# A change to a kernel

A Trainium2 kernel in Tile. Each change is traced through the code before it is run; then its result is given, and at the end why.

## The inputs

From the reference program:

~~~python
D_MODEL = 1024
BATCH = 1
SEQ = 256
DEPTH = 2
CHUNK = 64
Q_BLOCK = 128
N_MIXERS = 2
EPS = 1e-6
MLA_HEADS = 16
MLA_NOPE = 64
MLA_ROPE = 32
MLA_V = 64
MLA_Q_LORA = 384
MLA_KV_LORA = 256
MLA_IN = MLA_Q_LORA + MLA_KV_LORA + MLA_ROPE
ROPE_THETA = 10000.0
SSM_EXPAND = 2
D_INNER = SSM_EXPAND * D_MODEL
SSM_HEADDIM = 64
SSM_HEADS = D_INNER // SSM_HEADDIM
SSM_GROUPS = 4
SSM_HPG = SSM_HEADS // SSM_GROUPS
SSM_STATE = 128
SSM_CONV = 4
SSM_CHUNK = CHUNK
CONV_DIM = D_INNER + 2 * SSM_GROUPS * SSM_STATE
SSM_IN = D_INNER + CONV_DIM + SSM_HEADS
D_FF = 2816
N_EXPERTS = 8
TOP_K = 2
D_EXPERT = 2816
kernel_name = "hybrid_mla_mamba2_moe_adaln_stream"
~~~

The reference program's inputs, by name, type and shape:

~~~text
x: float32 [1, 256, 1024]
c: float32 [1, 1024]
positions: int32 [1, 256]
ada_w: float32 [2, 1024, 6144]
ada_b: float32 [2, 6144]
norm_g: float32 [2, 2, 1024]
mla_w_in: float32 [1, 1024, 672]
mla_q_norm: float32 [1, 384]
mla_kv_norm: float32 [1, 256]
mla_w_uq: float32 [1, 384, 1536]
mla_w_ukv: float32 [1, 256, 2048]
mla_w_out: float32 [1, 1024, 1024]
ssm_w_in: float32 [1, 1024, 5152]
ssm_conv_w: float32 [1, 4, 3072]
ssm_conv_b: float32 [1, 3072]
ssm_dt_bias: float32 [1, 32]
ssm_a_log: float32 [1, 32]
ssm_d: float32 [1, 32]
ssm_norm: float32 [1, 2048]
ssm_w_out: float32 [1, 2048, 1024]
ffn_w_gate: float32 [1, 1024, 2816]
ffn_w_up: float32 [1, 1024, 2816]
ffn_w_down: float32 [1, 2816, 1024]
moe_w_router: float32 [1, 1024, 8]
moe_w_gate: float32 [1, 8, 1024, 2816]
moe_w_up: float32 [1, 8, 1024, 2816]
moe_w_down: float32 [1, 8, 2816, 1024]
final_norm: float32 [1024]
~~~

## The kernel

This version passes the check below. Parts that the changes do not touch are left out, as marked.

~~~python
import math
from contextlib import ExitStack
import numpy as np
import concourse.bass as bass
import concourse.tile as tile
from concourse import mybir
from concourse.bass import ds
from concourse._compat import with_exitstack
F32 = mybir.dt.float32
F32R = mybir.dt.float32r
I32 = mybir.dt.int32
U32 = mybir.dt.uint32
AF = mybir.ActivationFunctionType
ALU = mybir.AluOpType
AX = mybir.AxisListType
PSUM = bass.MemoryType.PSUM
P = 128
S = 256
D = 1024
DC = D // P
EPS = 1e-6
NH, NOPE, ROPE, VD = 16, 64, 32, 64
QL, KVL = 384, 256
DFF = 2816
DI = 2048
SH, SHD, SG, SN = 32, 64, 4, 128
HPG = SH // SG
NE = 8
# ... lines 29 to 31 left out
C_ID, C_V, C_U, C_IOTA, C_FREQ, C_SIGN = 0, 128, 256, 384, 512, 513
NCONST = 514
# ... lines 34 to 45 left out
def rows(ap, n, off=0):
    return bass.AP(tensor=ap.tensor, offset=ap.offset + off, ap=[[P, n], [1, P]])
def bcast(ap, n, off=0, parts=P):
    return bass.AP(tensor=ap.tensor, offset=ap.offset + off, ap=[[0, parts], [1, n]])
@with_exitstack
def body(ctx: ExitStack, tc, x, c, positions, ada_w, ada_b, norm_g,
# ... lines 52 to 57 left out
    V, A, PE, G, SP = nc.vector, nc.scalar, nc.tensor, nc.gpsimd, nc.sync
    def mark(name, ap):
        if dbg is not None and name in dbg:
            SP.dma_start(dbg[name], ap)
# ... lines 62 to 81 stand in the diff
    def load(ap, k):
        n = ap.shape[1]
        t = raw(k * n).rearrange("p (k n) -> p k n", k=k)
        SP.dma_start(t, ap.rearrange("(k p) n -> p k n", p=P))
        return t
    def load8(ap):
        return [load(ap[h * 512:(h + 1) * 512, :], 4) for h in range(2)]
    def hilo(n):
        hi = hlp.tile([P, 1024], F32R, tag="whi", name="whi")
        lo = hlp.tile([P, 1024], F32R, tag="wlo", name="wlo")
        return hi[:, :n], lo[:, :n]
    def split(hi, lo, src):
        A.copy(hi, src)
        V.tensor_sub(lo, src, hi)
    def parts(w):
        k, n = w.shape[1], w.shape[2]
        step = min(k, 1024 // n)
        res = []
        for k0 in range(0, k, step):
            hi, lo = hilo(step * n)
            hi = hi.rearrange("p (k n) -> p k n", k=step)
            lo = lo.rearrange("p (k n) -> p k n", k=step)
            split(hi, lo, w[:, k0:k0 + step, :])
            res += [(hi[:, i, :], lo[:, i, :]) for i in range(step)]
        return res
    def unit8(w, c0, n):
# ... lines 108 to 149 stand in the diff
            V.scalar_tensor_tensor(acc, w[k // 4][:, k % 4, :], cond[:, k:k + 1], acc, op0=ALU.mult, op1=ALU.add)
        if keep is not None:
            return
        ps = pt()
        for m in range(4):
            PE.matmul(ps[:, m:m + 1], acc[:, m * P:(m + 1) * P], ones[:, 0:1], start=True, stop=True)
        V.tensor_add(mod[:, i, 4 * u:4 * u + 4], ps[:, :4], vecT[:, 0, 48 * i + 4 * u:48 * i + 4 * u + 4])
    gsc = pd.tile([P, 2, 2, DC], F32, name="gsc")
    def make_gsc(i, t):
        sc = mod[:, i, 24 * t + 8:24 * t + 16]
        g = vecT[:, 0, 96 + 16 * i + 8 * t:96 + 16 * i + 8 * t + 8]
        V.scalar_tensor_tensor(gsc[:, i, t, :], sc, 1.0, g, op0=ALU.add, op1=ALU.mult)
    hT_hi = pd.tile([P, DC, S], F32R, name="hT_hi")
    hT_lo = pd.tile([P, DC, S], F32R, name="hT_lo")
    def rstd_of(src, nch, scale):
        ps = pt()
        for k in range(nch):
            sq = nrm.tile([P, S], F32, tag="sq", name="sq")
            A.activation(sq, src(k), AF.Square)
            PE.matmul(ps[:, :S], ones, sq, start=(k == 0), stop=(k == nch - 1))
        r = nrm.tile([P, S], F32, tag="rstd", name="rstd")
# ... lines 171 to 215 stand in the diff
        V.tensor_scalar(kk, kk, MAGIC, None, op0=ALU.add)
        V.tensor_scalar(kk, kk, MAGIC, None, op0=ALU.subtract)
        pieces, rest = [], 2 * math.pi
        for bits in (5, 17, 26, None):
# ... lines 220 to 228 left out
        A.activation(ct, kk, AF.Sin, bias=halfpi, scale=-1.0)
        mark("ct", ct)
        mark("st", st)
        qT = mp.tile([98, NH, S], F32, name="qT")
        kT = mp.tile([98, NH, S], F32, name="kT")
# ... lines 234 to 236 left out
        G.memset(qT[96:97, :, 0:64], 1.0)
        G.memset(kT[96:98], 0.0)
        G.memset(kT[96:98, :, 192:256], NEG)
        G.memset(kT[96:97, :, 192:256], 0.0)
# ... lines 241 to 279 stand in the diff
            for k in range(n):
                g = vecT[:, 2, g0 + k:g0 + k + 1]
# ... lines 282 to 319 stand in the diff
        for part in range(2):
            ws = []
            for k in range(2):
                hi, lo = hilo(1024)
                split(hi.rearrange("p (h n) -> p h n", h=NH), lo.rearrange("p (h n) -> p h n", h=NH),
                      wh[k][:, :, part * 64:part * 64 + 64])
# ... lines 326 to 332 stand in the diff
                    V.tensor_copy(kT[0:64, 2 * t + 1, :], ps[64:128, :S])
# ... lines 334 to 358 stand in the diff
                V.reduce_max(mx[:, 0:1], sc[:, 0:128], axis=AX.X)
                V.reduce_max(mx[:, 1:2], sc[:, 128:384], axis=AX.X)
                V.tensor_scalar(mx, mx, -ATT_SCALE, None, op0=ALU.mult)
                pe = mw.tile([P, 384], F32, tag="pe", name="pe", bufs=3)
# ... lines 363 to 374 left out
                A.copy(pT, tp[:, :384])
                r0 = h2 * 64
                vs = slice(h * 64, h * 64 + 64)
                PE.matmul(ops[r0:r0 + 64, 0:128], v_sb[:, 0, vs], pT[:, 0:128], start=True, stop=True)
# ... lines 379 to 404 stand in the diff
            wg = load8(ffn_w_gate[0, :, s * 512:s * 512 + n])
            wu = load8(ffn_w_up[0, :, s * 512:s * 512 + n])
# ... lines 407 to 424 stand in the diff
        def ffn_down(s, ahi, alo, nch):
            last = s == nsl - 1
            for u in range(nch // 2):
                r0 = s * 512 + u * 256
                ws = parts(load(ffn_w_down[0, r0:r0 + 256, :], 2))
                for m in range(DC):
                    sl = slice(m * 128, (m + 1) * 128)
                    for k in range(2):
                        kk = 2 * u + k
                        mm3(yps[m // 2][:, (m % 2) * S:(m % 2 + 1) * S],
# ... lines 435 to 451 stand in the diff
        for k in range(DC):
            resid(yps[k // 2][:, (k % 2) * S:(k % 2 + 1) * S], k, 0, 1)
    mark("x2", xT)
    if stop == "ffn":
        return
    with ExitStack() as lctx:
# ... lines 458 to 469 left out
        dcol = sp1.tile([P, 16], F32, name="dcol")
# ... lines 471 to 476 left out
        V.tensor_copy(vr, cst[:, C_V:C_V + P])
        onesr = sp1.tile([P, P], F32R, name="onesr")
        V.tensor_copy(onesr, ones)
        umask = cst[:, C_U:C_U + P]
# ... lines 481 to 489 stand in the diff
        z = sp2.tile([32, S], F32, name="z")
        w = sp2.tile([32, S], F32, name="w")
        q = sp2.tile([32, S], F32, name="q")
        V.tensor_scalar(xb, ps[:32, :S], hcol[:, 0:1], None, op0=ALU.add)
        V.scalar_tensor_tensor(e, xb, -1.0, xb, op0=ALU.mult, op1=ALU.max)
        A.activation(e, e, AF.Exp, scale=-1.0)
        V.tensor_scalar(z, e, 2.0, None, op0=ALU.add)
# ... lines 497 to 502 left out
        V.scalar_tensor_tensor(q, q, 1.0, z, op0=ALU.add, op1=ALU.mult)
        V.tensor_scalar(xb, xb, 0.0, None, op0=ALU.max)
# ... lines 505 to 513 left out
        da_lo = sp1.tile([P, 2, SH], F32R, name="da_lo")
        split(da_hi, da_lo, dt_tok[:, :, 32:64])
        tail = sp1.tile([P, SH], F32, name="tail")
        tp = pt()
# ... lines 518 to 532 stand in the diff
            A.activation(t, ps, AF.Identity, bias=vecT[:, 1, 96 + ch:97 + ch], scale=cw(3))
            for j in range(1, 4):
                V.scalar_tensor_tensor(t[:, j:], ps[:, :S - j], cw(3 - j), t[:, j:],
                                       op0=ALU.mult, op1=ALU.add)
# ... lines 537 to 544 stand in the diff
        cb1 = sp1.tile([P, SG, P], F32, name="cb1")
        for g in range(SG):
            ps = pt()
            PE.matmul(ps[:, 0:256], bT[:, g, 0:128], cmT[:, g, :], start=True, stop=True)
            PE.matmul(ps[:, 256:384], bT[:, g, 128:256], cmT[:, g, 128:256], start=True, stop=True)
            V.tensor_mul(cb0[:, g, 0:128], ps[:, 0:128], umask)
            A.copy(cb0[:, g, 128:256], ps[:, 128:256])
# ... lines 552 to 562 stand in the diff
                for t in range(4):
                    PE.transpose(ps[:, t * P:(t + 1) * P], xg[:, t, j * P:(j + 1) * P], ident)
                V.tensor_tensor(xdt[:, j, :].rearrange("p (h d) -> p h d", h=HPG),
# ... lines 566 to 572 stand in the diff
            for q in range(2):
                h0 = HPG * g + 4 * q
                for j in range(2):
                    rs = []
# ... lines 577 to 587 left out
                    if j == 1:
                        ps = pt()
                        PE.matmul(ps, onesr, rs[0], start=True, stop=False)
                        PE.matmul(ps, onesr, rs[1], start=False, stop=True)
                        for i in range(4):
                            A.activation(m0[:, 4 * q + i, 128:256], ps[:, i * P:(i + 1) * P], AF.Exp,
                                         bias=tail[:, h0 + i:h0 + i + 1])
# ... lines 595 to 614 stand in the diff
            for t in range(4):
# ... lines 616 to 639 stand in the diff
    if stop == "ssm":
        return
    ep = scoped(ctx, "moe", 1, "left")
    rctx = dctx.enter_context(ExitStack())
    er = scoped(rctx, "router")
    x_tok = ep.tile([P, 2, D], F32, name="x_tok")
    wrt = er.tile([P, DC, NE], F32, name="wrt")
    SP.dma_start(wrt, moe_w_router[0].rearrange("(k p) n -> p k n", p=P))
# ... lines 648 to 684 stand in the diff
    V.tensor_copy(lgT, ps[:NE, :S])
    lg = er.tile([P, 2, NE], F32, name="lg")
    ps = pt()
    for j in range(2):
# ... lines 689 to 694 stand in the diff
    wts = er.tile([P, 2, 4], F32, name="wts")
    m12 = er.tile([P, 2, 2, NE], F32, name="m12")
    sel = ep.tile([P, 2, NE], F32, name="sel")
    gates = ep.tile([P, 2, NE], F32, name="gates")
# ... lines 699 to 718 left out
    ps = pt()
    PE.matmul(ps[:, 0:NE], umask, sel[:, 0, :], start=True, stop=True)
    PE.matmul(ps[:, NE:2 * NE], umask, sel[:, 1, :], start=True, stop=False)
    PE.matmul(ps[:, NE:2 * NE], ones, sel[:, 0, :], start=False, stop=True)
# ... lines 723 to 738 stand in the diff
    def gather(sel2, n):
        hi = ew.tile([P, 2, DC, P], F32R, tag="xe_hi", name="xe_hi")
        lo = ew.tile([P, 2, DC, P], F32R, tag="xe_lo", name="xe_lo")
        for cc in range(DC):
# ... lines 743 to 751 left out
    class Expert:
# ... lines 753 to 756 left out
        def prep(self):
# ... lines 758 to 762 left out
            A.copy(self.pT, ps[:, :S])
            self.gs = ew.tile([P, 1], F32, tag="gs", name="gs")
            self.gcol(self.gs, ps[:, S:S + 2 * NE].rearrange("p (z e) -> p z e", z=2))
# ... lines 766 to 772 stand in the diff
                for k in range(2):
                    kk = 2 * u + k
                    self.acc3(banks, n, self.xhi[:, kk, :], self.xlo[:, kk, :], *ws[k],
# ... lines 776 to 778 left out
        def acc3(banks, n, ahi, alo, whi, wlo, first, last):
            for a, w, f, l in ((ahi, whi, first, False), (ahi, wlo, False, False), (alo, whi, False, last)):
                for b in range((n + 511) // 512):
                    m = min(512, n - 512 * b)
                    PE.matmul(banks[b][:, :m], a, w[:, b * 512:b * 512 + m], start=f, stop=l)
        def silu(self, s):
            n = SL[s][1]
            self.sg = ew.tile([P, 1024], F32, tag="sg", name="sg")
# ... lines 787 to 789 left out
        def mul(self, s):
            n = SL[s][1]
            for b, bank in enumerate(self.acc["u", s]):
                m = min(512, n - 512 * b)
                sl = slice(b * 512, b * 512 + m)
                V.tensor_mul(self.sg[:, sl], self.sg[:, sl], bank[:, :m])
# ... lines 796 to 821 stand in the diff
            yhi = ew.tile([P, D], F32R, tag="yhi", name="yhi", bufs=1)
            ylo = ew.tile([P, D], F32R, tag="ylo", name="ylo", bufs=1)
            for nh in range(2):
                sl = slice(nh * 512, (nh + 1) * 512)
# ... lines 826 to 834 left out
    prev = None
    psel = None
    for e in range(NE):
        if e % 2 == 0:
            psel = ew.tile([P, 2, 2, P], F32R, tag="psel", name="psel")
# ... lines 840 to 845 stand in the diff
                    xe[0][:, i], xe[1][:, i])
        ex.stream("g", 0)
        ex.silu(0)
# ... lines 849 to 868 left out
        prev = ex
# ... lines 870 to 876 left out
        V.tensor_scalar(pos2, pos, float(P), None, op0=ALU.subtract)
# ... lines 878 to 911 left out
        ot = ew.tile([P, D], F32, tag="sg", name="ot")
# ... lines 913 to 923 left out
def kernel(**inputs):
# ... lines 925 to 929 left out
    for name, a in given:
        arrays[f"in_{name}_dram"] = a
        args.append(nc.dram_tensor(f"in_{name}_dram", a.shape, mybir.dt.from_np(a.dtype),
                                   kind="ExternalInput").ap())
    args.append(nc.dram_tensor("out_0_dram", (1, S, D), F32, kind="ExternalOutput").ap())
# ... lines 935 to 938 left out
~~~

## The check

Each version is built for the chip and then run in the instruction-level simulator with its race detector on. The run must end, and the outputs must be finite and agree with the reference within bounds. A version can fail by a data race, a semaphore race, a deadlock, NaN or inf, wrong values, a read of memory that it has not written, or a refusal by the build. The simulator fills memory that was never written with NaN and refuses most reads of bytes that still belong to an earlier tile. Tile gives a tile its slot at its first write; tiles of one tag take their slots in the order in which the code first writes them, while other ready work may be reordered; a deadlock over slots is found when the kernel is built.

## Change 1, to the kernel above

~~~diff
--- before.py
+++ after.py
@@ -62,20 +62,16 @@
     per = ctx.enter_context(tc.tile_pool(name="per", bufs=1, side="left"))
     rawp = ctx.enter_context(tc.tile_pool(name="rawp", bufs=8, side="left"))
     hlp = ctx.enter_context(tc.tile_pool(name="hlp", bufs=4, side="left"))
+    xctx = ctx.enter_context(ExitStack())
+    px = xctx.enter_context(tc.tile_pool(name="px", bufs=1, side="right"))
     dctx = ctx.enter_context(ExitStack())
     pd = dctx.enter_context(tc.tile_pool(name="pd", bufs=1, side="right"))
     nrm = dctx.enter_context(tc.tile_pool(name="nrm", bufs=2, side="right"))
     def scoped(ectx, name, bufs=1, side="right"):
         return ectx.enter_context(tc.tile_pool(name=name, bufs=bufs, side=side, reuse_waits="tile"))
-    psA = ctx.enter_context(tc.tile_pool(name="psA", bufs=4, space=PSUM))
-    psB = ctx.enter_context(tc.tile_pool(name="psB", bufs=2, space=PSUM))
-    psT = ctx.enter_context(tc.tile_pool(name="psT", bufs=2, space=PSUM))
-    def pa():
-        return psA.tile([P, 512], F32, tag="pa", name="pa")
-    def pb():
-        return psB.tile([P, 512], F32, tag="pb", name="pb")
+    psum = ctx.enter_context(tc.tile_pool(name="psum", bufs=8, space=PSUM))
     def pt():
-        return psT.tile([P, 512], F32, tag="pt", name="pt")
+        return psum.tile([P, 512], F32, tag="pt", name="pt")
     def raw(n):
         t = rawp.tile([P, 2048], F32, tag="raw", name="raw")
         return t[:, :n]
@@ -108,42 +104,30 @@
         return parts(w[0][:, :, c0:c0 + n]) + parts(w[1][:, :, c0:c0 + n])
     def cols(ws, sl):
         return [(hi[:, sl], lo[:, sl]) for hi, lo in ws]
-    cst = per.tile([P, NCONST], F32, name="cst")
-    SP.dma_start(cst, consts)
-    xctx = ExitStack()
-    x_in = scoped(xctx, "xin").tile([P, 2, D], F32, name="x_in")
-    SP.dma_start(x_in, x[0].rearrange("(j p) d -> p j d", p=P))
     cT = pd.tile([P, DC], F32, name="cT")
     SP.dma_start(cT, c.rearrange("o (k p) -> p (o k)", p=P))
-    vecs = pd.tile([P, 3, P], F32, name="vecs")
-    SP.dma_start(vecs[0:96, 0, :], rows(ada_b, 96))
-    SP.dma_start(vecs[96:128, 0, :], rows(norm_g, 32))
-    ident = cst[:, C_ID:C_ID + P]
+    cond = pd.tile([P, DC], F32, name="cond")
+    A.activation(cond, cT, AF.Silu)
     ones = per.tile([P, P], F32, name="ones")
+    g2row = per.tile([P, D], F32, name="g2row")
     V.memset(ones, 1.0)
     eps_t = per.tile([P, 1], F32, name="eps_t")
     V.memset(eps_t, EPS)
     halfpi = per.tile([P, 1], F32, name="halfpi")
     V.memset(halfpi, math.pi / 2)
-    cond = pd.tile([P, DC], F32, name="cond")
-    A.activation(cond, cT, AF.Silu)
-    xT = pd.tile([P, DC, S], F32, name="xT")
-    for q in range(4):
-        ps = pt()
-        for i in range(4):
-            cc, j = 2 * q + i // 2, i % 2
-            PE.transpose(ps[:, i * P:(i + 1) * P], x_in[:, j, cc * P:(cc + 1) * P], ident)
-        V.tensor_copy(xT[:, 2 * q:2 * q + 2, :], ps.rearrange("p (a s) -> p a s", a=2))
-    xctx.close()
+    cst = per.tile([P, NCONST], F32, name="cst")
+    ident = cst[:, C_ID:C_ID + P]
+    vecs = pd.tile([P, 3, P], F32, name="vecs")
     vecT = pd.tile([P, 3, P], F32, name="vecT")
     mod = pd.tile([P, 2, 48], F32, name="mod")
     def vec_block(b, n):
         ps = pt()
         PE.transpose(ps[:, :n], vecs[:n, b, :], ident[:n, :n])
         V.tensor_copy(vecT[:, b, :n], ps[:, :n])
-    vec_block(0, 128)
-    def ada_unit(i, u, keep=None):
+    def ada_unit(i, u, keep=None, between=None):
         w = load8(ada_w[i, :, u * 512:(u + 1) * 512])
+        if between is not None:
+            between()
         acc = nrm.tile([P, 512], F32, tag="acc", name="acc") if keep is None else keep
         V.tensor_scalar(acc, w[0][:, 0, :], cond[:, 0:1], None, op0=ALU.mult)
         for k in range(1, DC):
@@ -171,45 +155,66 @@
         A.activation(r, ps[:, :S], AF.Sqrt, bias=eps_t, scale=scale)
         V.reciprocal(r, r)
         return r
-    def normmod(i, t, full=None):
+    def normmod(i, t):
         r = rstd_of(lambda k: xT[:, k, :], DC, 1.0 / D)
         for k in range(DC):
             g, sh = gsc[:, i, t, k:k + 1], mod[:, i, 24 * t + k:24 * t + k + 1]
             tt = nrm.tile([P, S], F32, tag="tt", name="tt")
-            V.tensor_mul(tt, xT[:, k, :], r)
-            if full is None:
-                hh = nrm.tile([P, S], F32, tag="hh", name="hh")
-            else:
-                hh = full[:, k, :]
-            A.activation(hT_hi[:, k, :], tt, AF.Identity, bias=sh, scale=g)
-            V.tensor_scalar(hh, tt, g, sh, op0=ALU.mult, op1=ALU.add)
-            V.tensor_sub(hT_lo[:, k, :], hh, hT_hi[:, k, :])
+            V.scalar_tensor_tensor(tt, xT[:, k, :], g, r, op0=ALU.mult, op1=ALU.mult)
+            A.activation(hT_hi[:, k, :], tt, AF.Identity, bias=sh)
+            V.scalar_tensor_tensor(hT_lo[:, k, :], tt, sh, hT_hi[:, k, :], op0=ALU.add, op1=ALU.subtract)
     def mm3(ps, pairs, first=True, last=True, skip=False):
         n = len(pairs)
         for i, ((whi, wlo), (ahi, alo)) in enumerate(pairs):
             PE.matmul(ps, whi, ahi, start=(first and i == 0), stop=False, skip_group_check=skip)
             PE.matmul(ps, whi, alo, start=False, stop=False, skip_group_check=skip)
             PE.matmul(ps, wlo, ahi, start=False, stop=(last and i == n - 1), skip_group_check=skip)
+    def kouter(regions, act):
+        n = len(act)
+        for k in range(n):
+            for ps, first, ws, sl in regions:
+                mm3(ps, [((ws[k][0][:, sl], ws[k][1][:, sl]), act[k])], first=first and k == 0,
+                    last=k == n - 1, skip=True)
+    def halves(ps, ws):
+        return [(ps[:, t * S:(t + 1) * S], t == 0, ws, slice(t * 128, (t + 1) * 128)) for t in range(2)]
     def resid(ps, k, i, t):
         V.scalar_tensor_tensor(xT[:, k, :], ps, mod[:, i, 24 * t + 16 + k:24 * t + 17 + k], xT[:, k, :],
                                op0=ALU.mult, op1=ALU.add)
-    for u in range(4):
-        ada_unit(0, u)
+    xT = px.tile([P, DC, S], F32, name="xT")
+    with ExitStack() as ictx:
+        x_in = scoped(ictx, "xin").tile([P, 2, D], F32, name="x_in")
+        def x_load():
+            SP.dma_start(x_in, x[0].rearrange("(j p) d -> p j d", p=P))
+            SP.dma_start(cst, consts)
+        def vec_load():
+            SP.dma_start(vecs[0:96, 0, :], rows(ada_b, 96))
+            SP.dma_start(vecs[96:128, 0, :], rows(norm_g, 32))
+            SP.dma_start(vecs[0:3, 2, :], rows(mla_q_norm, 3))
+            SP.dma_start(vecs[3:5, 2, :], rows(mla_kv_norm, 2))
+            SP.dma_start(vecs[5:21, 2, :], rows(ssm_norm, 16))
+            vec_block(0, 128)
+            vec_block(2, 21)
+        ada_unit(0, 0, between=vec_load)
+        ada_unit(0, 1, between=x_load)
+        for q in range(4):
+            ps = pt()
+            for i in range(4):
+                cc, j = 2 * q + i // 2, i % 2
+                PE.transpose(ps[:, i * P:(i + 1) * P], x_in[:, j, cc * P:(cc + 1) * P], ident)
+            A.copy(xT[:, 2 * q:2 * q + 2, :], ps.rearrange("p (a s) -> p a s", a=2))
+        ada_unit(0, 2)
+        ada_unit(0, 3)
     make_gsc(0, 0)
     with ExitStack() as lctx:
         mp = scoped(lctx, "mla")
         pctx = lctx.enter_context(ExitStack())
         mi = scoped(pctx, "mlap")
-        SP.dma_start(vecs[0:3, 2, :], rows(mla_q_norm, 3))
-        SP.dma_start(vecs[3:5, 2, :], rows(mla_kv_norm, 2))
-        SP.dma_start(vecs[5:21, 2, :], rows(ssm_norm, 16))
         pos_i = nrm.tile([P, S], I32, tag="sq", name="pos_i")
         SP.dma_start(pos_i, bcast(positions, S))
-        vec_block(2, 21)
         ct = mp.tile([P, S], F32, name="ct")
         st = mp.tile([P, S], F32, name="st")
         ang = nrm.tile([P, S], F32, tag="tt", name="ang")
-        kk = nrm.tile([P, S], F32, tag="hh", name="kk")
+        kk = nrm.tile([P, S], F32, tag="rstd", name="kk")
         V.tensor_copy(ang, pos_i)
         V.tensor_scalar(ang, ang, cst[:, C_FREQ:C_FREQ + 1], None, op0=ALU.mult)
         V.tensor_scalar(kk, ang, 1.0 / (2 * math.pi), None, op0=ALU.mult)
@@ -241,39 +246,29 @@
         G.memset(kT[96:97, :, 64:128], NEG)
         normmod(0, 0)
         mark("h", hT_hi.bitcast(F32))
-        wa = load8(mla_w_in[0, :, 0:512])
-        wb = load(mla_w_in[0, :, 512:672], DC)
         act = [(hT_hi[:, k, :], hT_lo[:, k, :]) for k in range(DC)]
+        wkv = [load(mla_w_in[0, h * 512:(h + 1) * 512, QL:QL + KVL + ROPE], 4) for h in range(2)]
+        wq = [load(mla_w_in[0, h * 512:(h + 1) * 512, 0:QL], 4) for h in range(2)]
+        ws = []
+        for k0, n in ((0, 3), (3, 1), (4, 3), (7, 1)):
+            hi, lo = hilo(n * 320)
+            hi = hi.rearrange("p (k n) -> p k n", k=n)
+            lo = lo.rearrange("p (k n) -> p k n", k=n)
+            for d0, s0, m in ((0, 0, 288), (288, 272, 16), (304, 256, 16)):
+                split(hi[:, :, d0:d0 + m], lo[:, :, d0:d0 + m], wkv[k0 // 4][:, k0 % 4:k0 % 4 + n, s0:s0 + m])
+            ws += [(hi[:, i, :], lo[:, i, :]) for i in range(n)]
         pr = mi.tile([P, 5, S], F32, name="pr")
-        for u in range(3):
-            if u < 2:
-                ws = unit8(wa, u * 256, 256)
-            else:
-                ws = []
-                for h in range(2):
-                    hi, lo = hilo(4 * 192)
-                    hi = hi.rearrange("p (k n) -> p k n", k=4)
-                    lo = lo.rearrange("p (k n) -> p k n", k=4)
-                    for d0, s0, m in ((0, 0, 160), (160, 144, 16), (176, 128, 16)):
-                        split(hi[:, :, d0:d0 + m], lo[:, :, d0:d0 + m], wb[:, 4 * h:4 * h + 4, s0:s0 + m])
-                    ws += [(hi[:, i, :], lo[:, i, :]) for i in range(4)]
-            for t in range(2):
-                m = 64 if (u == 2 and t == 1) else 128
-                ps = pa()
-                sl = slice(t * 128, t * 128 + m)
-                mm3(ps[:m, :S], list(zip(cols(ws, sl), act)))
-                if m == 128:
-                    A.copy(pr[:, 2 * u + t, :], ps[:, :S])
-                else:
-                    t1 = mi.tile([32, S], F32, tag="t1", name="t1")
-                    t2 = mi.tile([32, S], F32, tag="t2", name="t2")
-                    V.tensor_mul(t1, ps[0:32, :S], ct[0:32, :])
-                    V.tensor_mul(t2, ps[32:64, :S], st[32:64, :])
-                    V.tensor_add(kT[64:96, 0, :], t1, t2)
+        ps, ps2 = pt(), pt()
+        kouter(halves(ps, ws) + [(ps2[:64, :S], True, ws, slice(256, 320))], act)
+        A.copy(pr[:, 3:5, :], ps.rearrange("p (t s) -> p t s", t=2))
+        t1 = mi.tile([32, S], F32, name="t1")
+        t2 = mi.tile([32, S], F32, name="t2")
+        V.tensor_mul(t1, ps2[0:32, :S], ct[0:32, :])
+        V.tensor_mul(t2, ps2[32:64, :S], st[32:64, :])
+        V.tensor_add(kT[64:96, 0, :], t1, t2)
         for h0, n in ((1, 1), (2, 2), (4, 4), (8, 8)):
             G.tensor_copy(kT[64:96, h0:h0 + n, :], kT[64:96, 0:n, :])
-        lat = []
-        for k0, n, g0 in ((0, 3, 0), (3, 2, 3)):
+        def latent(k0, n, g0):
             r = rstd_of(lambda k: pr[:, k0 + k, :], n, 1.0 / (n * P))
             hi = mi.tile([P, n, S], F32R, name=f"lat_hi{k0}")
             lo = mi.tile([P, n, S], F32R, name=f"lat_lo{k0}")
@@ -282,38 +277,13 @@
                 nt = nrm.tile([P, S], F32, tag="tt", name="nt")
                 V.scalar_tensor_tensor(nt, pr[:, k0 + k, :], g, r, op0=ALU.mult, op1=ALU.mult)
                 split(hi[:, k, :], lo[:, k, :], nt)
-            lat.append([(hi[:, k, :], lo[:, k, :]) for k in range(n)])
-        cq, ckv = lat
-        for b in range(2):
-            for i in range(2):
-                wh = load(mla_w_uq[0, :, (2 * b + i) * 384:(2 * b + i + 1) * 384], 3)
-                wh = wh.rearrange("p k (h n) -> p k h n", h=4)
-                hi, lo = hilo(3 * 256)
-                hi = hi.rearrange("p (k h n) -> p k h n", k=3, h=4)
-                lo = lo.rearrange("p (k h n) -> p k h n", k=3, h=4)
-                split(hi, lo, wh[:, :, :, 0:64])
-                h0 = b * 8 + i * 4
-                for t in range(2):
-                    ps = pa()
-                    mm3(ps[:, :S], [((hi[:, k, 2 * t:2 * t + 2, :], lo[:, k, 2 * t:2 * t + 2, :]), cq[k])
-                                    for k in range(3)])
-                    A.copy(qT[0:64, h0 + 2 * t, :], ps[0:64, :S])
-                    V.tensor_copy(qT[0:64, h0 + 2 * t + 1, :], ps[64:128, :S])
-                hi, lo = hilo(3 * 256)
-                hi = hi.rearrange("p (z k h n) -> p z k h n", z=2, k=3, h=4)
-                lo = lo.rearrange("p (z k h n) -> p z k h n", z=2, k=3, h=4)
-                for zz, d0, m, s0 in ((0, 0, 32, 64), (1, 0, 16, 80), (1, 16, 16, 64)):
-                    split(hi[:, zz, :, :, d0:d0 + m], lo[:, zz, :, :, d0:d0 + m], wh[:, :, :, s0:s0 + m])
-                sums = []
-                for zz, tab in ((0, ct), (1, st)):
-                    ps = pa()
-                    mm3(ps[:, :S], [((hi[:, zz, k], lo[:, zz, k]), cq[k]) for k in range(3)])
-                    tt = mi.tile([P, S], F32, tag=f"qr{zz}", name="qr", bufs=2)
-                    V.tensor_mul(tt, ps[:, :S], tab)
-                    sums.append(tt)
-                V.tensor_add(sums[0], sums[0], sums[1])
-                for q in range(4):
-                    A.copy(qT[64:96, h0 + q, :], sums[0][32 * q:32 * q + 32, :])
+            return [(hi[:, k, :], lo[:, k, :]) for k in range(n)]
+        ckv = latent(3, 2, 3)
+        ws = parts(wq[0]) + parts(wq[1])
+        ps, ps2 = pt(), pt()
+        for reg, k in ((ps[:, 0:S], 0), (ps[:, S:2 * S], 1), (ps2[:, 0:S], 2)):
+            mm3(reg, list(zip(cols(ws, slice(k * P, (k + 1) * P)), act)))
+            A.copy(pr[:, k, :], reg)
         v_sb = mp.tile([P, 2, NH * VD], F32, name="v_sb")
         wh = [load(mla_w_ukv[0, k * P:(k + 1) * P, :], 1)[:, 0, :].rearrange("p (h n) -> p h n", h=NH)
               for k in range(2)]
@@ -326,7 +296,7 @@
                 ws.append((hi, lo))
             if part == 0:
                 for t in range(8):
-                    ps = pa()
+                    ps = pt()
                     sl = slice(t * 128, (t + 1) * 128)
                     mm3(ps[:, :S], list(zip(cols(ws, sl), ckv)))
                     A.copy(kT[0:64, 2 * t, :], ps[0:64, :S])
@@ -334,25 +304,56 @@
             else:
                 for j in range(2):
                     for nh in range(2):
-                        ps = pa()
+                        ps = pt()
                         sl, js = slice(nh * 512, nh * 512 + 512), slice(j * 128, j * 128 + 128)
                         mm3(ps, list(zip(cols(ckv, js), cols(ws, sl))))
                         A.copy(v_sb[:, j, sl], ps)
+        cq = latent(0, 3, 0)
+        for b in range(2):
+            for i in range(2):
+                wh = load(mla_w_uq[0, :, (2 * b + i) * 384:(2 * b + i + 1) * 384], 3)
+                wh = wh.rearrange("p k (h n) -> p k h n", h=4)
+                hi, lo = hilo(3 * 256)
+                hi = hi.rearrange("p (k h n) -> p k h n", k=3, h=4)
+                lo = lo.rearrange("p (k h n) -> p k h n", k=3, h=4)
+                split(hi, lo, wh[:, :, :, 0:64])
+                h0 = b * 8 + i * 4
+                for t in range(2):
+                    ps = pt()
+                    mm3(ps[:, :S], [((hi[:, k, 2 * t:2 * t + 2, :], lo[:, k, 2 * t:2 * t + 2, :]), cq[k])
+                                    for k in range(3)])
+                    A.copy(qT[0:64, h0 + 2 * t, :], ps[0:64, :S])
+                    V.tensor_copy(qT[0:64, h0 + 2 * t + 1, :], ps[64:128, :S])
+                hi, lo = hilo(3 * 256)
+                hi = hi.rearrange("p (z k h n) -> p z k h n", z=2, k=3, h=4)
+                lo = lo.rearrange("p (z k h n) -> p z k h n", z=2, k=3, h=4)
+                for zz, d0, m, s0 in ((0, 0, 32, 64), (1, 0, 16, 80), (1, 16, 16, 64)):
+                    split(hi[:, zz, :, :, d0:d0 + m], lo[:, zz, :, :, d0:d0 + m], wh[:, :, :, s0:s0 + m])
+                sums = []
+                for zz, tab in ((0, ct), (1, st)):
+                    ps = pt()
+                    mm3(ps[:, :S], [((hi[:, zz, k], lo[:, zz, k]), cq[k]) for k in range(3)])
+                    tt = mi.tile([P, S], F32, tag=f"qr{zz}", name="qr", bufs=2)
+                    V.tensor_mul(tt, ps[:, :S], tab)
+                    sums.append(tt)
+                V.tensor_add(sums[0], sums[0], sums[1])
+                for q in range(4):
+                    A.copy(qT[64:96, h0 + q, :], sums[0][32 * q:32 * q + 32, :])
         mark("qT", qT)
         mark("kT", kT)
         mark("v", v_sb)
         pctx.close()
         mw = scoped(lctx, "mlaw", 2)
-        for u in range(4, 12):
-            ada_unit(0, u)
-        make_gsc(0, 1)
-        mark("mod0", mod[:, 0, :])
+        wo = load8(mla_w_out[0, :, 0:512]), load8(mla_w_out[0, :, 512:1024])
         oT_hi, oT_lo = hT_hi, hT_lo
+        yps = [pt() for _ in range(2)]
         for hp in range(NH // 2):
-            ops = pb()
+            if hp % 2 == 0:
+                ws = parts(wo[0][hp // 4][:, hp % 4:hp % 4 + 2, :])
+            ops = pt()
             for h2 in range(2):
                 h = 2 * hp + h2
-                sc = pa()
+                sc = pt()
                 PE.matmul(sc[:, 0:128], qT[:, h, 0:128], kT[:, h, 0:128], start=True, stop=True)
                 PE.matmul(sc[:, 128:384], qT[:, h, 128:256], kT[:, h, :], start=True, stop=True)
                 mx = mw.tile([P, 2], F32, tag="mx", name="mx")
@@ -379,26 +380,33 @@
                 PE.matmul(ops[r0:r0 + 64, 128:256], v_sb[:, 0, vs], pT[:, 128:256], start=True, stop=False)
                 PE.matmul(ops[r0:r0 + 64, 128:256], v_sb[:, 1, vs], pT[:, 256:384], start=False, stop=True)
             split(oT_hi[:, hp, :], oT_lo[:, hp, :], ops[:, :S])
-        mark("o", oT_hi.bitcast(F32))
+            kk = hp % 2
+            for m in range(4):
+                sl = slice(m * P, (m + 1) * P)
+                mm3(yps[m // 2][:, (m % 2) * S:(m % 2 + 1) * S],
+                    [((ws[kk][0][:, sl], ws[kk][1][:, sl]), (oT_hi[:, hp, :], oT_lo[:, hp, :]))],
+                    first=(hp == 0 and m % 2 == 0), last=(hp == NH // 2 - 1), skip=True)
+            if hp < 6:
+                ada_unit(0, 4 + hp)
+        make_gsc(0, 1)
+        for m in range(4):
+            resid(yps[m // 2][:, (m % 2) * S:(m % 2 + 1) * S], m, 0, 0)
         act = [(oT_hi[:, k, :], oT_lo[:, k, :]) for k in range(DC)]
-        for u2 in range(2):
-            wr = load8(mla_w_out[0, :, u2 * 512:(u2 + 1) * 512])
-            for u in range(2):
-                ws = unit8(wr, u * 256, 256)
-                for t in range(2):
-                    ps = pa()
-                    sl = slice(t * 128, (t + 1) * 128)
-                    mm3(ps[:, :S], list(zip(cols(ws, sl), act)))
-                    resid(ps[:, :S], 4 * u2 + 2 * u + t, 0, 0)
+        for u in range(2):
+            ws = unit8(wo[1], u * 256, 256)
+            ps = pt()
+            for t in range(2):
+                mm3(ps[:, t * S:(t + 1) * S], list(zip(cols(ws, slice(t * P, (t + 1) * P)), act)))
+            for t in range(2):
+                resid(ps[:, t * S:(t + 1) * S], 4 + 2 * u + t, 0, 0)
     mark("x1", xT)
     if stop == "mla":
         return
-    g2acc = pd.tile([P, D], F32, name="g2acc")
     with ExitStack() as lctx:
         fw = scoped(lctx, "ffn", 2)
         normmod(0, 1)
         act = [(hT_hi[:, k, :], hT_lo[:, k, :]) for k in range(DC)]
-        yps = [pa() for _ in range(4)]
+        yps = [pt() for _ in range(4)]
         nsl = (DFF + 511) // 512
         def ffn_gu(s):
             n = min(512, DFF - 512 * s)
@@ -407,18 +415,18 @@
             ahi = fw.tile([P, 4, S], F32R, tag="ahi", name="ahi")
             alo = fw.tile([P, 4, S], F32R, tag="alo", name="alo")
             for u in range(n // 256):
-                sgs = []
-                for w in (wg, wu):
-                    ws = unit8(w, u * 256, 256)
-                    ps = pb()
-                    for t in range(2):
-                        sl = slice(t * 128, (t + 1) * 128)
-                        mm3(ps[:, t * S:(t + 1) * S], list(zip(cols(ws, sl), act)))
-                    if w is wg:
-                        sg = fw.tile([P, 512], F32, tag="sg", name="sg")
-                        A.activation(sg, ps, AF.Silu)
-                    else:
-                        V.tensor_mul(sg, sg, ps)
+                pg, pu = pt(), pt()
+                wgs = unit8(wg, u * 256, 256)
+                if s == 0 and u == 0:
+                    wus = unit8(wu, u * 256, 256)
+                    kouter(halves(pg, wgs) + halves(pu, wus), act)
+                else:
+                    kouter(halves(pg, wgs), act)
+                    wus = unit8(wu, u * 256, 256)
+                    kouter(halves(pu, wus), act)
+                sg = fw.tile([P, 512], F32, tag="sg", name="sg")
+                A.activation(sg, pg, AF.Silu)
+                V.tensor_mul(sg, sg, pu)
                 a2 = sg.rearrange("p (t s) -> p t s", t=2)
                 split(ahi[:, 2 * u:2 * u + 2, :], alo[:, 2 * u:2 * u + 2, :], a2)
             return ahi, alo, n // P
@@ -435,17 +443,26 @@
                             [((ws[k][0][:, sl], ws[k][1][:, sl]), (ahi[:, kk, :], alo[:, kk, :]))],
                             first=(s == 0 and kk == 0 and m % 2 == 0),
                             last=(last and kk == nch - 1), skip=True)
+        def last_gate(u):
+            acc = nrm.tile([P, 512], F32, tag="acc", name="acc")
+            ada_unit(1, u, keep=acc)
+            sl = slice((u - 10) * 512, (u - 9) * 512)
+            ps = pt()
+            PE.matmul(ps, ones, acc, start=True, stop=True)
+            V.tensor_add(g2row[:, sl], ps, g2row[:, sl])
+        SP.dma_start(g2row, bcast(ada_b, D, off=2 * 6 * D - D))
+        todo = [(0, 10), (0, 11)] + [(1, u) for u in range(12)]
         prev = None
         for s in range(nsl):
             cur = ffn_gu(s)
             if prev is not None:
                 ffn_down(s - 1, *prev)
             prev = cur
-            for u in (2 * s, 2 * s + 1):
-                if u < 10:
-                    ada_unit(1, u)
+            for i, u in todo[14 * s // nsl:14 * (s + 1) // nsl]:
+                if i == 1 and u >= 10:
+                    last_gate(u)
                 else:
-                    ada_unit(1, u, keep=g2acc[:, (u - 10) * 512:(u - 9) * 512])
+                    ada_unit(i, u)
         ffn_down(nsl - 1, *prev)
         make_gsc(1, 0)
         make_gsc(1, 1)
@@ -481,9 +498,11 @@
         normmod(1, 0)
         act = [(hT_hi[:, k, :], hT_lo[:, k, :]) for k in range(DC)]
         wr = load(ssm_w_in[0, :, 5120:5152], DC)
-        ws = parts(wr)
-        ps = pb()
-        mm3(ps[:32, :S], list(zip(ws, act)))
+        wb = load8(ssm_w_in[0, :, 4096:4608])
+        wdt = parts(wr)
+        wb0 = unit8(wb, 0, 256)
+        ps, psb0 = pt(), pt()
+        kouter(halves(psb0, wb0) + [(ps[:32, :S], True, wdt, slice(0, 32))], act)
         dd = sp2.tile([64, S], F32, name="dd")
         xb = sp2.tile([32, S], F32, name="xb")
         e = sp2.tile([32, S], F32, name="e")
@@ -518,15 +537,13 @@
         PE.matmul(tp[:, :SH], vr, da_hi[:, 0, :], start=True, stop=False)
         PE.matmul(tp[:, :SH], vr, da_lo[:, 0, :], start=False, stop=True)
         V.tensor_copy(tail, tp[:, :SH])
-        def proj4(col, evac):
-            wr = load8(ssm_w_in[0, :, col:col + 512])
-            for u in range(2):
-                ws = unit8(wr, u * 256, 256)
-                for t in range(2):
-                    ps = pb()
-                    sl = slice(t * 128, (t + 1) * 128)
-                    mm3(ps[:, :S], list(zip(cols(ws, sl), act)))
-                    evac(2 * u + t, ps[:, :S])
+        def unit(w, u, evac, ps=None):
+            if ps is None:
+                ws = unit8(w, u * 256, 256)
+                ps = pt()
+                kouter(halves(ps, ws), act)
+            for t in range(2):
+                evac(2 * u + t, ps[:, t * S:(t + 1) * S])
         def conv(dst, ps, ch):
             cw = lambda j: vecT[:, 1, 24 * j + ch:24 * j + ch + 1]
             t = sc_.tile([P, S], F32, tag="cv", name="cv")
@@ -537,8 +554,11 @@
             A.activation(dst, t, AF.Silu)
         bT = sp2.tile([P, SG, S], F32, name="bT")
         cmT = sp2.tile([P, SG, S], F32, name="cmT")
-        proj4(4096, lambda t, ps: conv(bT[:, t, :], ps, 16 + t))
-        proj4(4608, lambda t, ps: conv(cmT[:, t, :], ps, 20 + t))
+        unit(wb, 0, lambda t, ps: conv(bT[:, t, :], ps, 16 + t), ps=psb0)
+        unit(wb, 1, lambda t, ps: conv(bT[:, t, :], ps, 16 + t))
+        wc = load8(ssm_w_in[0, :, 4608:5120])
+        for u in range(2):
+            unit(wc, u, lambda t, ps: conv(cmT[:, t, :], ps, 20 + t))
         mark("bT", bT)
         mark("cT", cmT)
         cb0 = sp1.tile([P, SG, S], F32, name="cb0")
@@ -552,11 +572,7 @@
             V.tensor_mul(cb1[:, g, :], ps[:, 256:384], umask)
         tctx.close()
         sw = scoped(lctx, "ssmw", 2)
-        def ssm_in(g):
-            xg = sw.tile([P, 4, S], F32, tag="xg", name="xg")
-            zg = sw.tile([P, 4, S], F32, tag="zg", name="zg")
-            proj4(2048 + 512 * g, lambda t, ps: conv(xg[:, t, :], ps, 4 * g + t))
-            proj4(512 * g, lambda t, ps: A.activation(zg[:, t, :], ps, AF.Silu))
+        def ssm_xdt(g, xg):
             xdt = sw.tile([P, 2, 512], F32, tag="xdt", name="xdt")
             for j in range(2):
                 ps = pt()
@@ -566,7 +582,7 @@
                                 ps.rearrange("p (h d) -> p h d", h=HPG),
                                 dt_tok[:, j, HPG * g:HPG * g + HPG].unsqueeze(2).to_broadcast([P, HPG, SHD]),
                                 ALU.mult)
-            return xg, zg, xdt
+            return xdt
         def ssm_decay(g):
             m0 = sw.tile([P, HPG, S], F32, tag="m0", name="m0", bufs=1)
             m1 = sw.tile([P, HPG, P], F32, tag="m1", name="m1", bufs=1)
@@ -595,20 +611,22 @@
             V.tensor_mul(m0, m0, cb0[:, g, :].unsqueeze(1).to_broadcast([P, HPG, S]))
             V.tensor_mul(m1, m1, cb1[:, g, :].unsqueeze(1).to_broadcast([P, HPG, P]))
             return m0, m1
-        yps = [pa() for _ in range(4)]
-        def ssm_out(g, xg, zg, xdt, m0, m1):
-            for t in range(4):
-                ps = pb()
-                for h2 in range(2):
-                    h = 2 * t + h2
-                    o = ps[64 * h2:64 * h2 + 64, 0:256]
+        yps = [pt() for _ in range(4)]
+        def ssm_y(g, xg, zg, xdt, m0, m1):
+            for t2 in range(2):
+                ps = pt()
+                for h4 in range(4):
+                    h = 4 * t2 + h4
+                    o = ps[64 * (h % 2):64 * (h % 2) + 64, (h4 // 2) * S:(h4 // 2 + 1) * S]
                     hs = slice(h * 64, h * 64 + 64)
                     PE.matmul(o, xdt[:, 0, hs], m0[:, h, :], start=True, stop=False, skip_group_check=True)
                     PE.matmul(o[:, 128:256], xdt[:, 1, hs], m1[:, h, :], start=False, stop=True,
                               skip_group_check=True)
-                V.scalar_tensor_tensor(xg[:, t, :], xg[:, t, :], dcol[:, 4 * g + t:4 * g + t + 1], ps[:, :S],
-                                       op0=ALU.mult, op1=ALU.add)
-                V.tensor_mul(xg[:, t, :], xg[:, t, :], zg[:, t, :])
+                for i in range(2):
+                    t = 2 * t2 + i
+                    V.scalar_tensor_tensor(xg[:, t, :], xg[:, t, :], dcol[:, 4 * g + t:4 * g + t + 1],
+                                           ps[:, i * S:(i + 1) * S], op0=ALU.mult, op1=ALU.add)
+                    V.tensor_mul(xg[:, t, :], xg[:, t, :], zg[:, t, :])
             r = rstd_of(lambda k: xg[:, k, :], 4, 1.0 / 512)
             yhi = sw.tile([P, 4, S], F32R, tag="yhi", name="yhi", bufs=1)
             ylo = sw.tile([P, 4, S], F32R, tag="ylo", name="ylo", bufs=1)
@@ -616,24 +634,41 @@
                 gn = vecT[:, 2, 5 + 4 * g + t:6 + 4 * g + t]
                 V.scalar_tensor_tensor(xg[:, t, :], xg[:, t, :], gn, r, op0=ALU.mult, op1=ALU.mult)
                 split(yhi[:, t, :], ylo[:, t, :], xg[:, t, :])
-            for u in range(2):
-                r0 = g * 512 + u * 256
-                ws = parts(load(ssm_w_out[0, r0:r0 + 256, :], 2))
-                for m in range(DC):
-                    sl = slice(m * 128, (m + 1) * 128)
-                    for k in range(2):
-                        kk = 2 * u + k
-                        mm3(yps[m // 2][:, (m % 2) * S:(m % 2 + 1) * S],
-                            [((ws[k][0][:, sl], ws[k][1][:, sl]), (yhi[:, kk, :], ylo[:, kk, :]))],
-                            first=(g == 0 and kk == 0 and m % 2 == 0),
-                            last=(g == SG - 1 and kk == 3), skip=True)
+            return yhi, ylo
+        def ssm_out(g, u, yhi, ylo):
+            r0 = g * 512 + u * 256
+            ws = parts(load(ssm_w_out[0, r0:r0 + 256, :], 2))
+            for m in range(DC):
+                sl = slice(m * 128, (m + 1) * 128)
+                for k in range(2):
+                    kk = 2 * u + k
+                    mm3(yps[m // 2][:, (m % 2) * S:(m % 2 + 1) * S],
+                        [((ws[k][0][:, sl], ws[k][1][:, sl]), (yhi[:, kk, :], ylo[:, kk, :]))],
+                        first=(g == 0 and kk == 0 and m % 2 == 0),
+                        last=(g == SG - 1 and kk == 3), skip=True)
         prev = None
         for g in range(SG):
-            cur = ssm_in(g)
+            xg = sw.tile([P, 4, S], F32, tag="xg", name="xg")
+            zg = sw.tile([P, 4, S], F32, tag="zg", name="zg")
+            cx = lambda t, ps: conv(xg[:, t, :], ps, 4 * g + t)
+            cz = lambda t, ps: A.activation(zg[:, t, :], ps, AF.Silu)
+            wx = load8(ssm_w_in[0, :, 2048 + 512 * g:2560 + 512 * g])
+            unit(wx, 0, cx)
             if prev is not None:
-                ssm_out(g - 1, *prev)
-            prev = cur + ssm_decay(g)
-        ssm_out(SG - 1, *prev)
+                y = ssm_y(g - 1, *prev)
+            unit(wx, 1, cx)
+            wz = load8(ssm_w_in[0, :, 512 * g:512 * g + 512])
+            unit(wz, 0, cz)
+            if prev is not None:
+                ssm_out(g - 1, 0, *y)
+            m = ssm_decay(g)
+            unit(wz, 1, cz)
+            if prev is not None:
+                ssm_out(g - 1, 1, *y)
+            prev = (xg, zg, ssm_xdt(g, xg)) + m
+        y = ssm_y(SG - 1, *prev)
+        ssm_out(SG - 1, 0, *y)
+        ssm_out(SG - 1, 1, *y)
         for k in range(DC):
             resid(yps[k // 2][:, (k % 2) * S:(k % 2 + 1) * S], k, 1, 0)
     mark("x3", xT)
@@ -648,37 +683,13 @@
     wrt_hi = er.tile([P, DC, NE], F32R, name="wrt_hi")
     wrt_lo = er.tile([P, DC, NE], F32R, name="wrt_lo")
     split(wrt_hi, wrt_lo, wrt)
-    fn_row = ep.tile([P, D], F32, name="fn_row")
-    SP.dma_start(fn_row, bcast(final_norm, D))
-    g2row = ep.tile([P, D], F32, name="g2row")
-    SP.dma_start(g2row, bcast(ada_b, D, off=2 * 6 * D - D))
-    for nh in range(2):
-        ps = pt()
-        PE.matmul(ps, ones, g2acc[:, nh * 512:(nh + 1) * 512], start=True, stop=True)
-        V.tensor_add(g2row[:, nh * 512:(nh + 1) * 512], ps, g2row[:, nh * 512:(nh + 1) * 512])
     ej = ep.tile([P, 2, S + 2 * NE], F32R, name="ej")
     zero = er.tile([P, 1], F32, name="zero")
     V.memset(zero, 0.0)
     V.tensor_copy(ej, zero.unsqueeze(2).to_broadcast([P, 2, S + 2 * NE]))
     for j in range(2):
         V.tensor_copy(ej[:, j, j * P:(j + 1) * P], ident)
-    for q in range(4):
-        ps = pt()
-        for i in range(4):
-            cc, j = 2 * q + i % 2, i // 2
-            PE.transpose(ps[:, i * P:(i + 1) * P], xT[:, cc, j * P:(j + 1) * P], ident)
-        V.tensor_copy(x_tok[:, :, 2 * q * P:(2 * q + 2) * P], ps.rearrange("p (j n) -> p j n", j=2))
-    hfull = er.tile([P, DC, S], F32, name="hfull")
-    normmod(1, 1, full=hfull)
-    htok_hi = ep.tile([P, 2, D], F32R, name="htok_hi")
-    htok_lo = ep.tile([P, 2, D], F32R, name="htok_lo")
-    for j in range(2):
-        for q in range(2):
-            ps = pt()
-            for i in range(4):
-                cc = 4 * q + i
-                PE.transpose(ps[:, i * P:(i + 1) * P], hfull[:, cc, j * P:(j + 1) * P], ident)
-            split(htok_hi[:, j, q * 512:(q + 1) * 512], htok_lo[:, j, q * 512:(q + 1) * 512], ps)
+    normmod(1, 1)
     ps = pt()
     mm3(ps[:NE, :S], [((wrt_hi[:, k, :], wrt_lo[:, k, :]), (hT_hi[:, k, :], hT_lo[:, k, :])) for k in range(DC)])
     lgT = er.tile([NE, S], F32, name="lgT")
@@ -689,6 +700,15 @@
         PE.transpose(ps[:, j * NE:(j + 1) * NE], lgT[:, j * P:(j + 1) * P], ident[:NE, :NE])
     V.tensor_copy(lg, ps[:, :2 * NE].rearrange("p (j n) -> p j n", j=2))
     mark("lg", lg)
+    htok_hi = ep.tile([P, 2, D], F32R, name="htok_hi")
+    htok_lo = ep.tile([P, 2, D], F32R, name="htok_lo")
+    for j in range(2):
+        for q in range(2):
+            for src, dst in ((hT_hi, htok_hi), (hT_lo, htok_lo)):
+                ps = pt()
+                for i in range(4):
+                    PE.transpose(ps[:, i * P:(i + 1) * P], src[:, 4 * q + i, j * P:(j + 1) * P].bitcast(F32), ident)
+                A.copy(dst[:, j, q * 512:(q + 1) * 512], ps)
     top = er.tile([P, 2, 8], F32, name="top")
     tix = er.tile([P, 2, 8], U32, name="tix")
     tif = er.tile([P, 2, 8], F32, name="tif")
@@ -723,16 +743,9 @@
     V.tensor_mul(pos, ps[:, :2 * NE].rearrange("p (j n) -> p j n", j=2), sel)
     V.tensor_scalar(pos, pos, 1.0, None, op0=ALU.subtract)
     mark("pos", pos)
-    cmx = er.tile([P, 1], F32, name="cmx")
-    cnt_i = ep.tile([P, 1], I32, name="cnt_i")
-    ps = pt()
-    PE.matmul(ps[:, 0:NE], ones, sel[:, 0, :], start=True, stop=False)
-    PE.matmul(ps[:, 0:NE], ones, sel[:, 1, :], start=False, stop=True)
-    V.reduce_max(cmx, ps[:, 0:NE], axis=AX.X)
-    V.tensor_copy(cnt_i, cmx)
     iota = cst[:, C_IOTA:C_IOTA + P]
     dctx.close()
-    ew = scoped(ctx, "moew", 2)
+    ew = scoped(ctx, "moew", 2, "left")
     def slots(dst, posc):
         for j in range(2):
             V.tensor_scalar(dst[:, j, :], iota, posc(j), None, op0=ALU.is_equal)
@@ -766,7 +779,7 @@
         def stream(self, which, s):
             w = self.wg if which == "g" else self.wu
             c0, n = SL[s]
-            banks = [pa() for _ in range(2)]
+            banks = [pt() for _ in range(2)]
             for u in range(4):
                 wr = load(w[u * 256:u * 256 + 256, c0:c0 + n], 2)
                 ws = parts(wr)
@@ -796,26 +809,26 @@
             self.a[s] = self.sg
         def tr(self, s):
             n = SL[s][1] // P
-            hi = ew.tile([P, 8, P], F32R, tag="at_hi", name="at_hi")
-            lo = ew.tile([P, 8, P], F32R, tag="at_lo", name="at_lo")
+            self.at[s] = []
             for q in range(0, n, 4):
                 m = min(4, n - q)
+                hi = ew.tile([P, 4, P], F32R, tag="at_hi", name="at_hi")
+                lo = ew.tile([P, 4, P], F32R, tag="at_lo", name="at_lo")
                 ps = pt()
                 for i in range(m):
                     PE.transpose(ps[:, i * P:(i + 1) * P], self.a[s][:, (q + i) * P:(q + i + 1) * P], ident)
                 pv = ps[:, :m * P].rearrange("p (k n) -> p k n", k=m)
-                split(hi[:, q:q + m, :], lo[:, q:q + m, :], pv)
-            self.at[s] = (hi, lo)
+                split(hi[:, :m, :], lo[:, :m, :], pv)
+                self.at[s] += [(hi[:, i, :], lo[:, i, :]) for i in range(m)]
         def down(self, s):
             c0, n = SL[s]
-            ahi, alo = self.at[s]
             if s == 0:
-                self.y = [pb() for _ in range(2)]
+                self.y = [pt() for _ in range(2)]
             for q in range(0, n // P, 2):
                 ws = parts(load(self.wd[c0 + q * P:c0 + (q + 2) * P, :], 2))
                 for k in range(2):
                     kk = q + k
-                    self.acc3(self.y, D, ahi[:, kk, :], alo[:, kk, :], *ws[k],
+                    self.acc3(self.y, D, *self.at[s][kk], *ws[k],
                               c0 + kk == 0, c0 // P + kk == DFF // P - 1)
         def scatter(self):
             yg = ew.tile([P, D], F32, tag="sg", name="yg")
@@ -840,6 +853,23 @@
             for i in range(2):
                 slots(psel[:, :, i, :], lambda j: pos[:, j, e + i:e + i + 1])
             xe = gather(psel, 2)
+        if e == 0:
+            for q in range(4):
+                ps = pt()
+                for i in range(4):
+                    cc, j = 2 * q + i % 2, i // 2
+                    PE.transpose(ps[:, i * P:(i + 1) * P], xT[:, cc, j * P:(j + 1) * P], ident)
+                V.tensor_copy(x_tok[:, :, 2 * q * P:(2 * q + 2) * P], ps.rearrange("p (j n) -> p j n", j=2))
+            cmx = ep.tile([P, 1], F32, name="cmx")
+            cnt_i = ep.tile([P, 1], I32, name="cnt_i")
+            ps = pt()
+            PE.matmul(ps[:, 0:NE], ones, sel[:, 0, :], start=True, stop=False)
+            PE.matmul(ps[:, 0:NE], ones, sel[:, 1, :], start=False, stop=True)
+            V.reduce_max(cmx, ps[:, 0:NE], axis=AX.X)
+            V.tensor_copy(cnt_i, cmx)
+            xctx.close()
+            fn_row = ep.tile([P, D], F32, name="fn_row")
+            SP.dma_start(fn_row, bcast(final_norm, D))
         i = e % 2
         ex = Expert(moe_w_gate[0, e], moe_w_up[0, e], moe_w_down[0, e], psel[:, :, i, :],
                     lambda dst, src, e=e: V.reduce_sum(dst, src[:, :, e], axis=AX.X),
~~~

### Trace

1. Hunks in order.
- Pools: `px` opens on the right under `xctx`. `psA`, `psB` and `psT` become one `psum` pool with `bufs=8` and tag `pt`.
- Prologue: the early DMAs of `cst`, `x_in` and `vecs` go, along with the early `vec_block(0, 128)`. `g2row` moves to `per`, and `ada_unit` gains `between`.
- `normmod` loses `full`. `kouter` and `halves` are added. `vec_load` and `x_load` are passed to ada units 0 and 1.
- MLA: `kk` takes tag `rstd`. The KV projection comes first, then `latent`, then Q, with V before UQ. The output projection joins the head loop for m 0..3.
- FFN: `kouter` on gate and up, a `todo` list, and `last_gate`.
- SSM: `unit` replaces `proj4`, two t's share a bank, and `ssm_out` splits by `u`.
- MoE: `htok` is transposed from `hT_hi` and `hT_lo`. The `x_tok` transposes, `cnt_i` and `fn_row` move into the expert loop. `ew` goes left. `at_hi` and `at_lo` become 4-wide.

2. PSUM slots, 8 banks of 2 KiB. In attention, `yps` holds 2, with `ops`, `sc`, `tp` and the ada `ps` beside it: 6 live. In the FFN, `yps` holds 4, `pg` and `pu` hold 2, and an ada or gate bank makes 7. In the SSM, `yps` holds 4 and the working banks come one or two at a time. `yps` is requested before the loop, but its slot comes with its first write, after `ops` of the first trip. No cycle shows.

3. Does `kouter` break accumulation? At k=0, `halves` gives t=0 `first=True` and t=1 False. The first matmul clears the bits of the whole bank, so the t=1 region finds clear bits and overwrites. The Trainium skill's PSUM page gives this as a valid idiom for disjoint columns. At k=1..7 every flag is off, so both regions add. `ps2[:64, :S]` lies in another bank with its own start. The `yps` writes in attention start only at `hp == 0 and m % 2 == 0`, and m=1 follows m=0 into the cleared bank. These sums hold.

4. Helper slots: `hlp` has 4 per tag. KV uses pieces of 960, 320, 960 and 320 columns, so 4. Q has n=384 and step 2, so two pieces per half, 4. The first FFN trip takes 2 for `wgs` and 2 for `wus`, 4. The SSM start takes 1 for `wdt` and 2 for `wb0`, 3. All fit.

5. Raw slots: `wo` keeps 4 of 8 through attention and each `ada_unit` needs 2. The largest new load is 4*384 = 1536 of 2048 columns. This fits.

6. Modulation columns: unit u fills 4u..4u+3. Attention runs units 4..9, which fill 16..39. `resid(..., 0, 0)` needs 16..23 and `normmod(0, 1)` needs 24..39, so both are covered. The FFN residual needs 40..47, from `(0, 10), (0, 11)` at the front of `todo`. With nsl=6, trip 0 takes `todo[0:2]`, trip 3 takes `todo[7:9]` and trip 5 takes `todo[11:14]`, which ends with units 10 and 11 of layer 1. `g2row` is loaded before the loop and added to in `last_gate`, so it has a writer first.

7. `cst` and its view `ident`. The old code issued `SP.dma_start(cst, consts)` directly after creating the tile. The diff removes that line, and the only replacement is inside `x_load`:
`SP.dma_start(cst, consts)`.
Who reads `ident` first? The calls run in this order:
`ada_unit(0, 0, between=vec_load)`
`ada_unit(0, 1, between=x_load)`.

8. Trip `ada_unit(0, 0)`: `load8` issues two DMAs, then `between()` runs `vec_load`. That issues five DMAs into `vecs`, then calls `vec_block(0, 128)`. Its body is `PE.transpose(ps[:, :n], vecs[:n, b, :], ident[:n, :n])` with n=128, so it reads `cst[:, 0:128]`. No DMA into `cst` has been traced at this point. `vec_block(2, 21)` then reads `cst[0:21, 0:21]` likewise. Only in the next call, `ada_unit(0, 1)`, does `x_load` write `cst`.

9. Could Tile reorder the load ahead of the transpose? Dependencies follow the traced program order. A write traced after a read is a write-after-read, so the DMA must come after the transpose. Nothing makes the transpose depend on the later DMA. Could another line write `cst` earlier? It is created in this hunk as `per.tile([P, NCONST], F32, name="cst")`, shortly before. The lines between it and the `vec_load` call are all printed, and none writes it. `ident` is only a slice. The tile has not even had a first write, which is when it would receive a slot.

10. Consequence: the identity operand of the first transpose is unwritten on every schedule. Where it reaches the simulator, the bytes are NaN. The read of never-written memory comes first.

11. Remaining places. The x transposes follow `x_load` in order, so their `ident` and `x_in` are written. In `normmod`, `(tt + sh) - hT_hi` equals the old low part, and all operands start at partition 0. The `htok` transposes use F32 bitcasts and an F32 identity, and copy out through ScalarE, which may read PSUM. `kk` under tag `rstd` has the same [P, S] shape, and its last use comes before the next `rstd` tile needs the slot. `xctx.close()` follows the `x_tok` transposes, the last readers of `xT` in the printed lines. `conv` on shared banks reads each half after `kouter` has ended. No second fault appears. Whether the space after `ew` moves left suffices cannot be formed from the printed lines.

12. Weighing: the read of `ident` before `cst` is loaded is certain on any schedule and sits at the start of the kernel, ahead of anything else. The forecast is a refusal or stop on a read of memory that was never written. A NaN found later, or a build complaint about a tile without a slot, is the less likely label.

Verdict before the run: it reads memory that it has not written, or goes out of bounds (chance of passing: 4 in 100).

### Result

The version read memory that it had not written, or went out of bounds.

~~~text
RuntimeError: Attempt to read data for sbuf tensor cst_87 (id: 12) accessed memory that's uninitialized
~~~

## Trying a fix

Steps 7 to 9 found it: `cst_87` is the tile `cst`, whose slice `ident` is read by `vec_block(0, 128)` before `x_load` fills it. The load must precede that transpose; placing it first in `vec_load` also keeps `vecT` ready for `ada_unit(0, 0)`.

~~~diff
--- before.py
+++ after.py
@@ -186,6 +186,6 @@
         def x_load():
             SP.dma_start(x_in, x[0].rearrange("(j p) d -> p j d", p=P))
+        def vec_load():
             SP.dma_start(cst, consts)
-        def vec_load():
             SP.dma_start(vecs[0:96, 0, :], rows(ada_b, 96))
             SP.dma_start(vecs[96:128, 0, :], rows(norm_g, 32))
~~~

With the load traced first in `vec_load`, both `vec_block` calls and the later x transposes depend on a written `cst`. The weight loads of the first unit still go ahead of it. No tile, slot or byte is added. The remaining risk is a second fault hidden by this early stop, above all the SBUF total once `ew` lies on the left and `fn_row` joins `ep` late. The trace found no such fault in the printed lines, so a pass is likely. Chance of passing: 88 in 100.

The patched version passed the check.

The run confirms that the patched version passes with `cst` loaded at the head of `vec_load`, and that the check met no second fault behind the stop; it was not run on a chip. The patch cures the fault, because both `vec_block` reads now follow the load. It gives up the place of that load behind the weight loads of `ada_unit(0, 1)`.

## Why change 1 failed

The rule comes from the check: a version can fail by a read of memory that it has not written, and here that read is refused. A load traced after a read can only be ordered behind it. Before the change, `SP.dma_start(cst, consts)` stood directly after the creation of the tile, ahead of `vec_block(0, 128)`.

A chip would be harmed too (not run): the Trainium skill's TensorE page gives a transpose as `in.T @ identity`, so leftover bytes in place of the identity would put wrong values into `vecT`, and from there into `mod` and `gsc`.

The trace in hindsight. Steps 7 to 9 decided it. Step 3 is false at "At k=1..7 every flag is off": `last=k == n - 1` sets `stop` at k=7; only the start flags are off, so the sums still hold. Step 5 is false at "The largest new load is 4*384 = 1536": the added `wo` and `wb` lines call `load8` with 512 columns, 4*512 = 2048, which fills the tile exactly and still fits. Step 5 also overstates at "`wo` keeps 4 of 8 through attention": `wo[0][0]` is last read by the `parts` call at `hp == 2`, so fewer are held after that, and the fit stands. Step 11 is too strong at "equals the old low part": the new `tt` multiplies by `g` before `r`, so the rounding can differ, but `hT_lo` is still the remainder that `hT_hi` leaves. The result settles step 12's doubt about the label: it was the refusal of the read. The space doubt in step 11 is settled for the check by the patched version, which differs only in where `cst` is loaded.

To carry over. When initial loads are moved into callbacks run at chosen points, list the callbacks in call order and check that each tile they load or read, including through a view such as `ident`, is written before its first reader, inside the callbacks or outside them.
